# A change to a kernel

A Trainium2 kernel in raw Bass. Each change is traced through the code before it is run; then its result is given, and at the end why.

## The inputs

From the reference program:

~~~python
D_MODEL = 1024
BATCH = 1
SEQ = 1024
DEPTH = 1
HEAD_DIM = 64
N_HEADS_DIL = D_MODEL // (2 * HEAD_DIM)
N_HEADS_NA = D_MODEL // (2 * HEAD_DIM)
WIDTH_DIL = N_HEADS_DIL * HEAD_DIM
WIDTH_NA = N_HEADS_NA * HEAD_DIM
MIX_WIDTH = WIDTH_DIL + WIDTH_NA
DIL_PATTERNS = ((128, 1), (512, 4), (2048, 16))
DIL_BLOCK = 64
GRID_W = 64
NA_WIN_ROWS = 8
NA_WIN_COLS = 16
NA_Q_ROWS = 4
NA_Q_COLS = 16
NA_K_COLS = 32
N_GROUPS = 4
EXPERTS_PER_GROUP = 4
N_EXPERTS = N_GROUPS * EXPERTS_PER_GROUP
TOP_K_EXPERT = 2
D_EXPERT = 256
RMS_EPS = 1e-6
NEG_INF = -1e30
D_MIX = D_MODEL
EPS = 1e-6
GLA_HEADS = 4
GLA_DV_TOTAL = D_MIX // 2
GLA_DK_TOTAL = GLA_DV_TOTAL // 2
GLA_DK = GLA_DK_TOTAL // GLA_HEADS
GLA_DV = GLA_DV_TOTAL // GLA_HEADS
GLA_LOW_RANK = 16
GLA_GATE_NORM = 16.0
GLA_CHUNK = 64
S5_WIDTH = D_MIX // 4
S5_GROUP = 16
S5_GROUPS = S5_WIDTH // S5_GROUP
S5_STATE = 64
S5_DT_MIN = 1e-3
S5_DT_MAX = 1e-1
RG_WIDTH = D_MIX // 4
RG_HEADS = 4
RG_HEAD_DIM = RG_WIDTH // RG_HEADS
def setup_inputs(seed=0):
    out = dict(first_inputs(seed))
    for name, value in second_inputs(seed + 1).items():
        if name != "x":
            out[name + "_2"] = value
    return out
def setup_inputs(seed=0):
    import zlib
    import numpy as np
    out = dict(_drawn_inputs(seed))
    spreads = {}
    factors = {'b_group': 5.342,
     'b_router': 3.451,
     's5_lambda_re_2': 200.0,
     's5_lambda_im_2': 34.92,
     's5_log_dt_2': 30.344,
     's5_c_re_2': 21.416,
     's5_b_re_2': 8.0,
     's5_b_im_2': 8.0,
     's5_c_im_2': 8.0}
    for name, (base, spread) in spreads.items():
        noise = np.random.default_rng([zlib.crc32(name.encode()), seed]).standard_normal(out[name].shape)
        drawn = base * np.exp(spread * noise) if base else spread * noise
        out[name] = __import__('jax').numpy.asarray(drawn.astype(out[name].dtype))
    for name, factor in factors.items():
        out[name] = (out[name] * factor).astype(out[name].dtype)
    return out
~~~

## The kernel

This version passes the check below. Parts that the changes do not touch are left out, as marked.

~~~python
import concourse.bass as bass
from concourse import mybir
from contextlib import ExitStack
import numpy as np
P = 128
S = 1024
D = 1024
NT = D // P
HALF = 512
DH = 64
NH = 16
NEG = -1e30
EPS = 1e-6
SLOTS = 4
RING = 4
STRIP = 1920
NF, NI = 7 * P, 5 * P
N_EXP, N_GRP, EPG = 16, 4, 4
F_EXP = 256
NBLK = 2 * S // P + N_EXP - 1
XPG = 6
XBUF = 3
FF = 22
FF_GROUPS = [range(0, 6), range(6, 12), range(12, 18), range(18, FF)]
FF_KEEP = 7
FFN_STEPS = [("up", j) for j in FF_GROUPS[0]]
# ... lines 27 to 29 left out
CH = 64
GLA_STEPS = [("o", 0), ("o", 1), ("sum", 0), ("o", 2), ("root", 0), ("sum", 1), ("o", 3), ("root", 1), ("sum", 2),
             ("root", 2), ("sum", 3), ("root", 3)]
NCH = S // CH
PCOLS = {}
# ... lines 35 to 41 left out
MCOLS = {}
# ... lines 43 to 46 left out
NCOL = _at
def key_tiles(h, i):
    if h < 8:
        return 0, 8
    return (max(i - 2, 0), min(i + 3, 8)) if 2 <= i <= 5 else ((0, 4) if i < 2 else (4, 8))
def build(nc, xT, params, w_in, w_out, w_moe, w_in2, w_out2, w_up, w_down, dil_strip, na_strip, s5_b, s5_c, out):
    f32, i32, u32 = mybir.dt.float32, mybir.dt.int32, mybir.dt.uint32
    ALU, ACT, AX = mybir.AluOpType, mybir.ActivationFunctionType, mybir.AxisListType
    x_slots = nc.dram_tensor("x_slots", (NBLK * P, D), f32, kind="Internal").ap()
    y_slots = nc.dram_tensor("y_slots", (NBLK * P, D), f32, kind="Internal").ap()
    ctx = ExitStack()
    with ctx:
        def sb(name, shape, dt=f32):
            return ctx.enter_context(nc.sbuf_tensor(name, shape, dt))
        def sem(name):
            return ctx.enter_context(nc.semaphore(name))
        f32r = mybir.dt.float32r
        with ExitStack() as second:
            hTr = [second.enter_context(nc.sbuf_tensor(f"hT_part{t}", [P, S], f32r)) for t in range(NT)]
            Wr = [second.enter_context(nc.sbuf_tensor(f"work_part{t}", [P, S], f32r)) for t in range(37)]
        hT = sb("hT", [P, NT, S])
        W = sb("work", [P, 37, S])
        ring = sb("ring", [P, RING, NT * P])
        bT = W[:, 29:37, :]
        cst = sb("cst", [P, NCOL])
        small = sb("small", [P, 40, 8])
        s5p = sb("s5p", [P, 26, 8])
        sp4 = sb("sp4", [P, 2])
        epsc = sb("epsc", [P, 1])
        negm = sb("negm", [P, 4])
        den = sb("den", [P, 4])
        rden = sb("rden", [P, 4])
        zeros = sb("zeros", [P, NT])
        std = sb("std", [P, 4, NT])
        decay = sb("decay", [P, 2, NCH])
        PS = [ctx.enter_context(nc.psum_tensor(f"ps{i}", [P, S], f32)) for i in range(SLOTS)]
        BHI = [Wr[29 + t][:, :] for t in range(NT)]
        WHI, WLO = [Wr[25][:, :], Wr[27][:, :]], [Wr[26][:, :], Wr[28][:, :]]
        WHI_F = [a.bitcast(f32) for a in WHI]
        def par(name, c=0, n=1):
            return cst[:, PCOLS[name] + c:PCOLS[name] + c + n]
        def mat(name, c=0, n=P):
            return cst[:, MCOLS[name] + c:MCOLS[name] + c + n]
        ones, ident = mat("ones"), mat("ident")
        w_loaded = [sem(f"w_loaded{i}") for i in range(RING)]
        mm_done = sem("mm_done")
# ... lines 93 to 107 left out
        ysum_added = sem("ysum_added")
        out_stored = sem("out_stored")
        sq_ready, sq_used, std_ready, normed = sem("sq_ready"), sem("sq_used"), sem("std_ready"), sem("normed")
        eps_set = sem("eps_set")
        whi_ready, wlo_ready = sem("whi_ready"), sem("wlo_ready")
        xn_ready, xhi_ready, xlo_ready = sem("xn_ready"), sem("xhi_ready"), sem("xlo_ready")
        prod_ready, ffhi_ready = sem("prod_ready"), sem("ffhi_ready")
        qkv_ready, vT_ready = sem("qkv_ready"), sem("vT_ready")
        inverse_ready, root_spread = sem("inverse_ready"), sem("root_spread")
        scores_ready, exp_done, probs_ready, pT_ready, heads_done = (
            sem("scores_ready"), sem("exp_done"), sem("probs_ready"), sem("pT_ready"), sem("heads_done"))
        h_ready = sem("h_ready")
        gdiff_ready, gexp_done, tdiff_ready, texp_done = (
            sem("gdiff_ready"), sem("gexp_done"), sem("tdiff_ready"), sem("texp_done"))
        silu_ready = sem("silu_ready")
        in2_ready = sem("in2_ready")
        qz_ready, onep_ready, s5v_ready, pool_link, s5c_ready = (sem(n) for n in ("qz_ready", "onep_ready", "s5v_ready", "pool_link", "s5c_ready"))
        conv_ready, gates_ready, tanh_ready, root_ready, ggate_ready, rg_ready = (
            sem("conv_ready"), sem("gates_ready"), sem("tanh_ready"), sem("root_ready"), sem("ggate_ready"), sem("rg_ready"))
        s5b_ready, s5bT_ready, s5x_ready, s5y_ready, s5g_ready, s5s_ready, s5_ready = (
# ... lines 128 to 144 left out
        U_UP = U_OUT2 + 8
        split_units = list(range(0, U_IN2)) + list(range(U_UP, len(units)))
        split_of = {u: n for n, u in enumerate(split_units)}
        at = [0]
        def take(k):
            at[0] += k
            return at[0] - k
        norms = []
        sq_base = [0]
        emptied = {}
        def done(n):
            return n + 1 - sum((c["use"] < n) + (c["root_use"] < n) for c in norms)
        split_base = [0]
        xn_base = [0]
        def add_norm(src, gain, dst, scratch, tiles, use, root_use=None, parts=None):
            root_use = use + 1 if root_use is None else root_use
            norms.append(dict(src=src, gain=gain, dst=dst, scratch=scratch, tiles=tiles, use=use, sq0=sq_base[0],
                              index=len(norms), parts=parts, lo0=split_base[0], xn0=xn_base[0], root_use=root_use))
            xn_base[0] += tiles
            if parts:
                split_base[0] += tiles
            sq_base[0] += tiles
            emptied[use] = (std_ready, len(norms))
            emptied[root_use] = (xn_ready, xn_base[0])
            return norms[-1]
        Hp = [hT[:, t, :] for t in range(NT)]
        Bp = [bT[:, t, :] for t in range(NT)]
        Wp = [W[:, t, :] for t in range(29)]
        n_mix = add_norm(Hp, "norm_mix", (Wp[19:22] * 3)[0:8], Wp[22:25], 8, take(2),
                         parts=(BHI, [hTr[t][:, :] for t in range(NT)]))
        U_QKV = [take(1) for m in range(16)]
        U_VT, U_V = [], []
        for m in range(9):
            if m < 8:
                U_VT.append(take(1))
            if m >= 1:
                U_V.append(take(1))
        LAG_T, LAG_O = 2, 3
        NU = NH * NT
        use_s, use_t, use_o = {}, {}, {}
        for t in range(NU + LAG_O):
            if t < NU:
                use_s[t] = take(1)
            if 0 <= t - LAG_T < NU:
                use_t[t - LAG_T] = take(1)
            if 0 <= t - LAG_O < NU:
                use_o[t - LAG_O] = take(1)
        YHI, YLO = [Wr[t][:, :] for t in range(8)], [Wr[8 + t][:, :] for t in range(8)]
        n_dil = add_norm(Bp[0:4], "g_out", Bp[0:4], Wp[16:19], 4, take(1), at[0] + 1, parts=(YHI[0:4], YLO[0:4]))
        n_na = add_norm(Bp[4:8], "g_out", Bp[4:8], Wp[19:22], 4, take(1), at[0] + 1, parts=(YHI[4:8], YLO[4:8]))
        take(2)
        P_OUT = take(8)
        n_ffn = add_norm(Hp, "norm_ffn", Bp, Wp[19:22], 8, take(2))
        P_ROUTE = take(1)
        P_XTM = take(8)
        P_RANK = take(1)
        use_x, use_g, use_y, use_h = {}, {}, {}, {}
        for t in range(NBLK + 2):
            for lag, of in ((0, use_x), (1, use_g), (2, use_y), (1, use_h)):
                if 0 <= t - lag < NBLK:
                    of[t - lag] = take(1)
        P_YSUM = take(8)
        n_fin1 = add_norm(Hp, "norm_final", Hp, Wp[22:25], 8, take(2))
        n_att2 = add_norm(Hp, "attn_norm", Bp, Wp[22:25], 8, take(2))
        MAIN = [take(1) for _ in range(6)]
        P_S5T = take(2)
        P_RG, P_BU, P_CX = [], [], []
# ... lines 212 to 222 left out
        P_GLU = take(2)
        MAIN.append(take(1))
        n_rg = add_norm(Wp[2:4], "rg_norm", Wp[2:4], [Wp[19], Wp[20], Wp[23]], 2, take(1), at[0] + 3)
        n_s5 = add_norm(Wp[0:2], "s5_norm", Wp[0:2], [Wp[19], Wp[20], Wp[21]], 2, take(1), at[0] + 3)
        P_GK = take(2)
        take(2)
        MAIN += [take(1), take(1)]
        P_KLT = take(2)
        P_KV = take(8)
        P_SC = take(4)
        P_O, gla_sum, gla_root = {}, {}, {}
        for what, h in GLA_STEPS:
            {"o": P_O, "sum": gla_sum, "root": gla_root}[what][h] = take(1)
        n_gla = [add_norm([Wp[4 + h] if h < 2 else Wp[17 + h]], "gla_norm", [Bp[h]],
                          [Bp[4], None, Bp[5]] if h % 2 == 0 else [Wp[21], None, Wp[22]], 1, gla_sum[h], gla_root[h]) for h in range(4)]
        P_OUT2 = take(8)
        XLO = [Wr[t][:, :] for t in range(8)]
        n_mlp = add_norm(Hp, "mlp_norm", (Wp[19:22] * 3)[0:8], Wp[22:25], 8, take(2), parts=(BHI, XLO))
        P_UP, P_DOWN = {}, {}
        for what, i in FFN_STEPS:
# ... lines 243 to 247 left out
        FHI = [Wr[8 + i][:, :] for i in range(FF_KEEP)]
        FHI_F = [a.bitcast(f32) for a in FHI]
        FLO = [Wr[8 + FF_KEEP + i][:, :] for i in range(FF_KEEP)]
        n_fin2 = add_norm(Hp, "final_norm", Hp, Wp[22:25], 8, take(2))
        for m in range(16):
            emptied[U_QKV[m]] = (qkv_ready, m + 1)
        for m in range(8):
            emptied[U_VT[m]], emptied[U_V[m]] = (vT_ready, m + 1), (qkv_ready, 16 + m + 1)
        for u in range(NU):
            emptied[use_s[u]], emptied[use_t[u]], emptied[use_o[u]] = (scores_ready, u + 1), (pT_ready, u + 1), (heads_done, u + 1)
        emptied[P_ROUTE], emptied[P_RANK] = (gdiff_ready, 1), (rank_read, 1)
        for b in range(NBLK):
            emptied[use_x[b]], emptied[use_g[b]] = (xT_ready, b + 1), (up_ready, b + 1)
            emptied[use_h[b]], emptied[use_y[b]] = (hT_ready, b + 1), (y_ready, b + 1)
        for m in range(8):
            emptied[P_OUT + m] = (h_ready, m + 1)
            emptied[P_XTM + m] = (xtm_ready, m + 1)
            emptied[P_YSUM + m] = (ysum_ready, m + 1)
            emptied[P_OUT2 + m] = (h_ready, 8 + m + 1)
            for g in range(4):
                emptied[P_DOWN[g] + m] = (h_ready, 16 + 8 * g + m + 1)
            emptied[P_KV + m] = (state_ready, m + 1)
            emptied[P_BU[m]] = emptied[P_BU[m] + 1] = (s5in_ready, m + 1)
            emptied[P_CX[m]] = (s5y_ready, m + 1)
        for m in range(19):
            emptied[MAIN[m]] = (in2_ready, m + 1)
        for m in range(2):
            emptied[P_S5T + m] = (s5bT_ready, m + 1)
            emptied[P_GLU + m] = (s5s_ready, m + 1)
            emptied[P_GK + m] = (gk_biased, m + 1)
            emptied[P_KLT + m] = (klT_ready, m + 1)
        for m in range(4):
            emptied[P_RG[m]] = (gates_ready, m + 1)
            emptied[P_SC + m] = (intra_ready, m + 1)
            emptied[P_O[m]] = (o_ready, m + 1)
        for j in range(FF):
            emptied[P_UP[j]] = (conv1_ready, j + 1)
            emptied[P_UP[j] + 1] = (prod_ready, j + 1)
        unit_use = U_QKV + U_VT + [P_OUT + m for m in range(8)]
        unit_use += MAIN[0:16] + MAIN[17:19]
# ... lines 288 to 291 left out
        PG_U, PG_RX, PG_RG, PG_Q, PG_K, PG_V, PG_G = 0, 2, 4, 6, 8, 10, 14
        def pair(p0):
            return W[:, p0:p0 + 2, :]
        EC, ES, TA, TB = [Wp[19], Wp[21]], [Wp[20], Wp[22]], Wp[23], Wp[24]
        VR, VI, QA, QB = [Wp[25], Wp[10]], [Wp[26], Wp[11]], Wp[12], Wp[13]
        BT, YS = [Wp[27], Wp[28]], [Wp[4], Wp[5]]
        cmat = Wp[18][:, 0:512].rearrange("p (c j n) -> p c j n", c=2, j=8)
        block = ctx.enter_context(nc.Block())
        RV = {"L": (0, 160), "gd": (160, 32), "oh": (192, 32), "gm": (224, 8), "gw": (232, 8), "v4": (240, 32),
# ... lines 301 to 307 left out
        def R(name):
            a, n = RV[name]
            return routing[:, a:a + n]
        XB = [Wp[10], Wp[11]]
        XT = [Wp[12], Bp[6]]
        SG = [Wp[0][:, 0:F_EXP], Wp[0][:, F_EXP:2 * F_EXP]]
        HA = [Wp[0][:, 2 * F_EXP:3 * F_EXP], Wp[0][:, 3 * F_EXP:4 * F_EXP]]
        HAT = [Wp[1][:, 0:F_EXP], Wp[1][:, F_EXP:2 * F_EXP]]
        YB = [Wp[2], Wp[3], Wp[4]]
        xw = W[:, 13:13 + XBUF * XPG, :].rearrange("p a b -> p (a b)")
        YG = [Wp[13 + i] for i in range(4)]
        @block.sync
        def _(sp):
            def experts():
                for e in range(N_EXP):
                    if e == 0:
                        sp.wait_ge(mm_done, done(P_OUT + 7))
                        sp.wait_ge(heads_done, NU)
                    if e == 1:
                        sp.wait_ge(normed, n_ffn["index"] + 1)
# ... lines 328 to 359 left out
        STRIPS = [hT[:, 0:2, :].rearrange("p a b -> p (a b)")[:, 0:STRIP],
                  hT[:, 2:4, :].rearrange("p a b -> p (a b)")[:, 0:STRIP]]
        SB = [hT[:, 4, :], hT[:, 5, :], W[:, 24, :]]
        PT = [hT[:, 6, :], hT[:, 7, :]]
        @block.gpsimd
        def _(pool):
            pool.memset(epsc[:], EPS).then_inc(eps_set, 1)
            pool.memset(zeros[:], 0.0).then_inc(eps_set, 1)
            def split(n):
                u = split_units[n]
                cols = units[u].shape[-1]
                pool.wait_ge(w_loaded[u % RING], 16 * (u // RING + 1))
                if n >= 2:
                    pool.wait_ge(mm_done, done(unit_use[split_units[n - 2]]))
                w = ring[:, u % RING, 0:cols]
                pool.tensor_copy(WHI[n % 2][:, 0:cols], w).then_inc(whi_ready, 1)
                pool.wait_ge(whi_ready, n + 1)
                pool.tensor_tensor(WLO[n % 2][:, 0:cols], w, WHI_F[n % 2][:, 0:cols], ALU.subtract).then_inc(wlo_ready, 1)
# ... lines 378 to 381 left out
            for h in range(NH):
                if h >= 2:
                    pool.wait_ge(scores_ready, NT * (h - 1))
                if h < 8:
                    pool.dma_start(STRIPS[h % 2], dil_strip[h]).then_inc(strip_loaded[h % 2], 16)
# ... lines 387 to 390 left out
            split(25)
            pool.wait_ge(heads_done, NU)
            pool.dma_start(hT[:], xT).then_inc(x_again, 16)
            for n in range(26, 32):
# ... lines 395 to 420 left out
            def link(ins):
                links[0] += 1
                ins.then_inc(pool_link, 1)
                pool.wait_ge(pool_link, links[0])
# ... lines 425 to 439 left out
        def _(pe):
            def slot(n):
                if n >= SLOTS:
                    pe.wait_ge(*emptied[n - SLOTS])
                return PS[n % SLOTS]
            def unit(u):
                pe.wait_ge(w_loaded[u % RING], 16 * (u // RING + 1))
                return ring[:, u % RING, :]
            def column_tile(u, n, rhs, kt=NT):
                ps, w = slot(n), unit(u)
                for half in range(2):
                    for k in range(kt):
                        mm = pe.matmul(ps[:, half * HALF:(half + 1) * HALF], w[:, k * P:(k + 1) * P],
                                       rhs[k][:, half * HALF:(half + 1) * HALF], start=(k == 0), stop=(k == kt - 1))
                        if half == 1 and k == kt - 1:
                            mm.then_inc(mm_done, 1)
# ... lines 456 to 489 left out
            def token_tile(u, n, lhs):
                ps, w = slot(n), unit(u)
                for tt in range(NT):
                    for k in range(NT):
                        mm = pe.matmul(ps[:, tt * P:(tt + 1) * P], lhs[k][:, tt * P:(tt + 1) * P],
                                       w[:, k * P:(k + 1) * P], start=(k == 0), stop=(k == NT - 1))
                mm.then_inc(mm_done, 1)
            def norm_sum(c):
                ps = slot(c["use"])
                pe.matmul(ps[:, 0:NT], ones, zeros[:], start=True, stop=False)
                for t in range(c["tiles"]):
                    pe.wait_ge(sq_ready, c["sq0"] + t + 1)
                    for tt in range(NT):
                        mm = pe.matmul(ps[:, tt:tt + 1], c["scratch"][t % 2][:, tt * P:(tt + 1) * P], ones[:, 0:1],
                                       start=False, stop=(t == c["tiles"] - 1 and tt == NT - 1))
                    mm.then_inc(sq_used, 1)
            def norm_root(c):
                pe.wait_ge(inverse_ready, c["index"] + 1)
                ps = slot(c["root_use"])
                for half in range(2):
                    mm = pe.matmul(ps[:, half * HALF:(half + 1) * HALF], ones, c["scratch"][2][:, half * HALF:(half + 1) * HALF],
                                   start=True, stop=True)
                mm.then_inc(root_spread, 1)
            def norm(c):
                norm_sum(c)
                norm_root(c)
            pe.wait_ge(cst_loaded, 16)
            pe.wait_ge(eps_set, 2)
            norm(n_mix)
            first_pair(U_IN, U_QKV[0], U_QKV[1], BHI, xlo_ready, n_mix["lo0"], n_mix["parts"][1])
            for m in range(2, 16):
                parts_tile(U_IN + m, U_QKV[m], *n_mix["parts"])
            for m in range(9):
                if m < 8:
                    parts_tile(U_IN + 16 + m, U_VT[m], *n_mix["parts"])
                if m >= 1:
                    pe.wait_ge(vT_ready, m)
                    ps = slot(U_V[m - 1])
                    for tt in range(NT):
                        mm = pe.transpose(ps[:, tt * P:(tt + 1) * P], Wp[24][:, tt * P:(tt + 1) * P], ident)
                    mm.then_inc(mm_done, 1)
            def scores(u):
                h, i = u // NT, u % NT
                k0, k1 = key_tiles(h, i)
                ps = slot(use_s[u])
                r = slice((h % 2) * DH, (h % 2 + 1) * DH)
                q, k = Wp[h // 2][r, :], Wp[8 + h // 2][r, :]
                for c0 in range(k0 * P, k1 * P, HALF):
                    c1 = min(c0 + HALF, k1 * P)
                    mm = pe.matmul(ps[:, c0 - k0 * P:c1 - k0 * P], q[:, i * P:(i + 1) * P],
                                   k[:, c0:c1], start=True, stop=True)
                mm.then_inc(mm_done, 1)
            def turn(u):
                k0, k1 = key_tiles(u // NT, u % NT)
                pe.wait_ge(probs_ready, u + 1)
                ps = slot(use_t[u])
                for j in range(k1 - k0):
                    mm = pe.transpose(ps[:, j * P:(j + 1) * P], SB[u % 3][:, j * P:(j + 1) * P], ident)
                mm.then_inc(mm_done, 1)
            def mix(u):
                h = u // NT
                k0, k1 = key_tiles(h, u % NT)
                pe.wait_ge(pT_ready, u + 1)
                ps = slot(use_o[u])
                for j in range(k1 - k0):
                    mm = pe.matmul(ps[0:DH, 0:P], Wp[16 + k0 + j][:, h * DH:(h + 1) * DH],
                                   PT[u % 2][:, j * P:(j + 1) * P], start=(j == 0), stop=(j == k1 - k0 - 1))
                mm.then_inc(mm_done, 1)
            pe.wait_ge(qkv_ready, 24)
            for t in range(NU + LAG_O):
                if t < NU:
                    scores(t)
                if 0 <= t - LAG_T < NU:
                    turn(t - LAG_T)
                if 0 <= t - LAG_O < NU:
                    mix(t - LAG_O)
            norm_sum(n_dil)
            norm_sum(n_na)
            norm_root(n_dil)
            norm_root(n_na)
            first_pair(U_OUT, P_OUT, P_OUT + 1, YHI, xlo_ready, n_dil["lo0"], YLO)
            for m in range(2, 8):
                parts_tile(U_OUT + m, P_OUT + m, YHI, YLO)
            norm(n_ffn)
            pe.wait_ge(normed, n_ffn["index"] + 1)
            ps = slot(P_ROUTE)
            for tt in range(NT):
                for k in range(NT):
                    mm = pe.matmul(ps[:, tt * 20:(tt + 1) * 20], Bp[k][:, tt * P:(tt + 1) * P],
                                   mat("route", k * 20, 20), start=(k == 0), stop=(k == NT - 1))
            mm.then_inc(mm_done, 1)
            for tt in range(NT):
                ps = slot(P_XTM + tt)
                for k in range(NT):
                    mm = pe.transpose(ps[:, k * P:(k + 1) * P], Bp[k][:, tt * P:(tt + 1) * P], ident)
                mm.then_inc(mm_done, 1)
            pe.wait_ge(member_ready, 1)
            ps = slot(P_RANK)
            pe.matmul(ps[:, 0:P], mat("before"), R("member"), start=True, stop=True)
            pe.matmul(ps[:, HALF:HALF + P], ones, R("member"), start=True, stop=True).then_inc(mm_done, 1)
            pe.wait_ge(dispatch_ready, 1)
            pages = {}
            def block_x(b):
                pe.wait_ge(block_loaded[b % 2], 16 * (b // 2 + 1))
                ps = slot(use_x[b])
                for k in range(NT):
                    mm = pe.transpose(ps[:, k * P:(k + 1) * P], XB[b % 2][:, k * P:(k + 1) * P], ident)
                mm.then_inc(mm_done, 1)
            def block_g(b):
                pages[b] = pe.value_load(R("page_i")[0:1, b:b + 1].bitcast(i32), min_val=0, max_val=2 * XPG * S)
                pe.wait_ge(expert_loaded, pe.value_load(R("wait_i")[0:1, b:b + 1].bitcast(i32), min_val=1, max_val=N_EXP))
                pe.wait_ge(xT_ready, b + 1)
                ps = slot(use_g[b])
                for k in range(NT):
                    mm = pe.matmul(ps[:, 0:HALF], XT[b % 2][:, k * P:(k + 1) * P], xw[:, bass.ds(pages[b] + k * HALF, HALF)],
                                   start=(k == 0), stop=(k == NT - 1))
                mm.then_inc(mm_done, 1)
            def block_h(b):
                pe.wait_ge(up_ready, b + 1)
                ps = slot(use_h[b])
                for f in range(2):
                    mm = pe.transpose(ps[:, f * P:(f + 1) * P], HA[b % 2][:, f * P:(f + 1) * P], ident)
                mm.then_inc(mm_done, 1)
            def block_y(b):
                pe.wait_ge(hT_ready, b + 1)
                ps = slot(use_y[b])
                for half in range(2):
                    for f in range(2):
                        mm = pe.matmul(ps[:, half * HALF:(half + 1) * HALF], HAT[b % 2][:, f * P:(f + 1) * P],
                                       xw[:, bass.ds(pages[b] + 4 * S + f * S + half * HALF, HALF)], start=(f == 0), stop=(f == 1))
                mm.then_inc(mm_done, 1)
# ... lines 621 to 780 left out
        def _(act):
            links = [0]
            def link(ins):
                links[0] += 1
                ins.then_inc(act_link, 1)
                act.wait_ge(act_link, links[0])
            def norm_squares(c, gate=None):
                for t in range(c["tiles"]):
                    if gate is not None:
                        gate(t)
                    if c["sq0"] + t >= 2:
                        act.wait_ge(sq_used, c["sq0"] + t - 1)
                    act.activation(c["scratch"][t % 2], c["src"][t], ACT.Square).then_inc(sq_ready, 1)
            def norm_std(c):
                act.wait_ge(sq_used, c["sq0"] + c["tiles"])
                if c["index"] >= 4:
                    act.wait_ge(inverse_ready, c["index"] - 3)
                act.activation(std[:, c["index"] % 4, :], PS[c["use"] % SLOTS][:, 0:NT], ACT.Sqrt, bias=epsc[:],
                               scale=1.0 / (P * c["tiles"])).then_inc(std_ready, 1)
            def norm(c, gate=None):
                norm_squares(c, gate)
                norm_std(c)
            def norm_parts(c):
                for t in range(c["tiles"]):
                    act.wait_ge(xn_ready, c["xn0"] + t + 1)
                    act.activation(c["parts"][0][t], c["dst"][t], ACT.Copy).then_inc(xhi_ready, 1)
            act.wait_ge(eps_set, 1)
            def x_gate(t):
                if t % 2 == 0:
                    act.wait_ge(x_loaded[t // 2], 16)
# ... lines 811 to 813 left out
            for m in range(24):
                if m >= 16:
                    if m > 16:
                        act.wait_ge(mm_done, done(U_V[m - 17]))
                    act.wait_ge(mm_done, done(U_VT[m - 16]))
                    act.activation(Wp[24], PS[U_VT[m - 16] % SLOTS][:, :], ACT.Copy).then_inc(vT_ready, 1)
                n = U_QKV[m] if m < 16 else U_V[m - 16]
                act.wait_ge(mm_done, done(n))
# ... lines 822 to 824 left out
                else:
                    dst = W[:, 16:24, (m - 16) * P:(m - 15) * P]
                    src = ps[:, :].rearrange("p (a b) -> p a b", a=NT)
                act.activation(dst, src, ACT.Copy, scale=DH ** -0.5 if m < 8 else 1.0).then_inc(qkv_ready, 1)
            def expo(u):
                k0, k1 = key_tiles(u // NT, u % NT)
                act.wait_ge(scores_ready, u + 1)
                s = SB[u % 3][:, 0:(k1 - k0) * P]
                act.activation(s, s, ACT.Exp, bias=negm[:, u % 4:u % 4 + 1], scale=-1.0,
                               accum_out=den[:, u % 4:u % 4 + 1]).then_inc(exp_done, 1)
            def copy_pT(u):
                k0, k1 = key_tiles(u // NT, u % NT)
                n = use_t[u]
                act.wait_ge(mm_done, done(n))
                if u >= 2:
                    act.wait_ge(mm_done, done(use_o[u - 2]))
                act.activation(PT[u % 2][:, 0:(k1 - k0) * P], PS[n % SLOTS][:, 0:(k1 - k0) * P], ACT.Copy).then_inc(pT_ready, 1)
            for t in range(NU + LAG_T):
                if t < NU:
                    expo(t)
                if t >= LAG_T:
                    copy_pT(t - LAG_T)
            def heads_gate(t):
                act.wait_ge(heads_done, NU)
            norm(n_dil, heads_gate)
            norm(n_na, heads_gate)
            norm_parts(n_dil)
            norm_parts(n_na)
            def h_gate(t):
                act.wait_ge(h_ready, t + 1)
            norm(n_ffn, h_gate)
            act.wait_ge(gdiff_ready, 1)
            act.activation(R("gd"), R("gd"), ACT.Exp).then_inc(gexp_done, 1)
            act.wait_ge(tdiff_ready, 1)
            act.activation(R("d1"), R("d1"), ACT.Exp).then_inc(texp_done, 1)
            for tt in range(NT):
                act.wait_ge(mm_done, done(P_XTM + tt))
                act.activation(Wp[tt], PS[(P_XTM + tt) % SLOTS][:, :], ACT.Copy).then_inc(xtm_ready, 1)
            act.wait_ge(x_scattered, 16 * 2 * NT)
            def block_xT(b):
                act.wait_ge(mm_done, done(use_x[b]))
                if b >= 2:
                    act.wait_ge(mm_done, done(use_g[b - 2]))
                act.activation(XT[b % 2], PS[use_x[b] % SLOTS][:, :], ACT.Copy).then_inc(xT_ready, 1)
            def block_silu(b):
                act.wait_ge(mm_done, done(use_g[b]))
                if b >= 2:
                    act.wait_ge(up_ready, b - 1)
                act.activation(SG[b % 2], PS[use_g[b] % SLOTS][:, 0:F_EXP], ACT.Silu).then_inc(silu_ready, 1)
            def block_store(b):
                act.wait_ge(y_ready, b + 1)
                act.dma_start(y_slots[b * P:(b + 1) * P, :], YB[b % 3]).then_inc(y_stored[b % 3], 16)
# ... lines 877 to 880 left out
            def moe_gate(t):
                act.wait_ge(ysum_ready, NT)
            norm(n_fin1, moe_gate)
            def fin1_gate(t):
                act.wait_ge(xn_ready, n_fin1["xn0"] + t + 1)
# ... lines 886 to 891 left out
            def take_out(count=1):
                for _ in range(count):
# ... lines 894 to 902 left out
                    else:
                        act.wait_ge(s5g_ready, 2)
                        dst, src = Wp[5][0:16, :], ps[0:16, :]
                    act.activation(dst, src, ACT.Copy, scale=DH ** -0.5 if m in (6, 7) else 1.0).then_inc(in2_ready, 1)
            take_out(6)
            for c in range(2):
                act.wait_ge(mm_done, done(P_S5T + c))
                act.activation(BT[c], PS[(P_S5T + c) % SLOTS][:, :], ACT.Copy).then_inc(s5bT_ready, 1)
            for c in range(2):
                for gate in range(2):
# ... lines 913 to 936 left out
            def rg_gate(t):
                act.wait_ge(rg_ready, 2)
            norm_squares(n_rg, rg_gate)
            take_out(1)
            def s5_gate(t):
                act.wait_ge(s5_ready, 2)
# ... lines 943 to 960 left out
            for m in range(2):
                n = P_KLT + m
                act.wait_ge(mm_done, done(n))
                act.activation(Wp[21 + m], PS[n % SLOTS][:, :], ACT.Copy).then_inc(klT_ready, 1)
            for h in range(4):
                act.activation(Wp[PG_G + h], Wp[PG_G + h], ACT.Silu).then_inc(gsilu, 1)
            for h in range(5):
                if h < 4:
                    act.wait_ge(mm_done, done(P_O[h]))
                    if h >= 2:
                        act.wait_ge(mm_done, done(P_SC + 3))
                    act.activation(n_gla[h]["src"][0], PS[P_O[h] % SLOTS][:, :], ACT.Copy).then_inc(o_ready, 1)
                    act.wait_ge(o_ready, h + 1)
                    norm_squares(n_gla[h])
                if h >= 1:
                    norm_std(n_gla[h - 1])
            def out2_gate(t):
                act.wait_ge(h_ready, 8 + t + 1)
            norm(n_mlp, out2_gate)
            norm_parts(n_mlp)
            for j in range(FF):
# ... lines 982 to 990 left out
                if j >= FF_KEEP:
                    act.wait_ge(mm_done, done(P_DOWN[group_of[j - FF_KEEP]] + 7))
                act.activation(FHI[j % FF_KEEP], Wp[22 + j % 3], ACT.Copy).then_inc(ffhi_ready, 1)
            def down_gate(t):
                act.wait_ge(h_ready, 16 + 8 * 3 + t + 1)
            norm(n_fin2, down_gate)
        @block.vector
        def _(dve):
            links = [0]
            def link(ins):
                links[0] += 1
                ins.then_inc(dve_link, 1)
                dve.wait_ge(dve_link, links[0])
            def norm_inverse(c):
                r = std[:, c["index"] % 4, :]
                dve.wait_ge(std_ready, c["index"] + 1)
                link(dve.reciprocal(r, r))
                dve.tensor_tensor(c["scratch"][2].rearrange("p (t n) -> p t n", n=P), r.unsqueeze(2).to_broadcast([P, NT, P]),
                                  ident.unsqueeze(1).to_broadcast([P, NT, P]), ALU.mult).then_inc(inverse_ready, 1)
            def norm_apply(c):
                r = PS[c["root_use"] % SLOTS][:, :]
# ... lines 1012 to 1022 left out
                        dve.tensor_tensor(c["parts"][1][t - 1], c["dst"][t - 1], c["parts"][0][t - 1].bitcast(f32),
                                          ALU.subtract).then_inc(xlo_ready, 1)
# ... lines 1025 to 1028 left out
            def norm(c):
                norm_inverse(c)
                norm_apply(c)
# ... lines 1032 to 1035 left out
            def tmp():
                return small[:, free.pop(0), :]
            def ts(out, a, s1, s2, op0, op1=ALU.bypass):
                if s2 is None:
                    link(dve.tensor_scalar(out, a, s1, None, op0))
                else:
                    link(dve.tensor_scalar(out, a, s1, s2, op0, op1))
            def tt(out, a, b, op):
                link(dve.tensor_tensor(out, a, b, op))
            def tt_(out, a, b, op, signal=None):
                ins = dve.tensor_tensor(out, a, b, op)
                if signal is None:
                    link(ins)
                else:
                    ins.then_inc(signal, 1)
                    dve.wait_ge(signal, 1)
            def stt(out, a, s, b, op0, op1):
                link(dve.scalar_tensor_tensor(out=out, in0=a, scalar=s, in1=b, op0=op0, op1=op1))
            MAGIC = 12582912.0
# ... lines 1055 to 1072 left out
            def keep(n):
                del free[:]
                free.extend(range(n, 40))
# ... lines 1076 to 1096 left out
            def series(out, first, coefs):
                ts(out, x2, first, coefs[0], ALU.mult, ALU.add)
                for q in coefs[1:]:
                    tt(out, out, x2, ALU.mult)
                    ts(out, out, q, None, ALU.add)
# ... lines 1102 to 1154 left out
            def biased(u):
                h, i = u // NT, u % NT
                k0, k1 = key_tiles(h, i)
                nk = (k1 - k0) * P
                n = use_s[u]
                if i == 0:
                    dve.wait_ge(strip_loaded[h % 2], 16 * (h // 2 + 1))
                dve.wait_ge(mm_done, done(n))
                if u >= 3:
                    dve.wait_ge(mm_done, done(use_t[u - 3]))
                st = STRIPS[h % 2]
                if h < 8:
                    bias = st[:, 896 - P * i:896 - P * i + nk]
                elif 2 <= i <= 5:
                    bias = st[:, NF:NF + NI]
                else:
                    bias = st[:, (3 + k0 - i) * P:(3 + k0 - i) * P + nk]
                dve.tensor_tensor_reduce(out=SB[u % 3][:, 0:nk], in0=PS[n % SLOTS][:, 0:nk], in1=bias, scale=-1.0,
                                         scalar=3.0e38, op0=ALU.add, op1=ALU.min,
                                         accum_out=negm[:, u % 4:u % 4 + 1]).then_inc(scores_ready, 1)
            def scaled(u):
                k0, k1 = key_tiles(u // NT, u % NT)
                dve.wait_ge(exp_done, u + 1)
                rd = rden[:, u % 4:u % 4 + 1]
                link(dve.reciprocal(rd, den[:, u % 4:u % 4 + 1]))
                s = SB[u % 3][:, 0:(k1 - k0) * P]
                dve.tensor_scalar(s, s, rd, None, ALU.mult).then_inc(probs_ready, 1)
            def head_out(u):
                h, i = u // NT, u % NT
                n = use_o[u]
                r0 = (h % 2) * DH
                dve.wait_ge(mm_done, done(n))
                dve.tensor_copy(Bp[h // 2][r0:r0 + DH, i * P:(i + 1) * P], PS[n % SLOTS][0:DH, 0:P]).then_inc(heads_done, 1)
            for t in range(NU + LAG_O + 1):
                if t < NU:
                    biased(t)
                if 0 <= t - 1 < NU:
                    scaled(t - 1)
                if 0 <= t - LAG_O - 1 < NU:
                    head_out(t - LAG_O - 1)
            norm_inverse(n_dil)
            norm_inverse(n_na)
            norm_apply(n_dil)
            norm_apply(n_na)
            def add_to_h(n0, base):
                for m in range(8):
                    dve.wait_ge(mm_done, done(n0 + m))
                    dve.tensor_tensor(Hp[m], PS[(n0 + m) % SLOTS][:, :], Hp[m], ALU.add).then_inc(h_ready, 1)
# ... lines 1203 to 1205 left out
            def v3(name, n):
                return R(name).rearrange("p (t n) -> p t n", n=n)
            def bc(name, n):
                return R(name).unsqueeze(2).to_broadcast([P, NT, n])
# ... lines 1210 to 1216 left out
            def first_of_max(oh, vals, mx, t4):
                link(dve.tensor_tensor(v3(t4, 4), vals, bc(mx, 4), ALU.is_equal))
                link(dve.tensor_tensor(v3(t4, 4), v3(t4, 4), tie, ALU.mult))
                link(dve.tensor_reduce(R("tm"), v3(t4, 4), AX.X, ALU.max))
                link(dve.tensor_tensor(v3(oh, 4), v3(t4, 4), bc("tm", 4), ALU.is_equal))
# ... lines 1222 to 1246 left out
            def by_tile(name):
                return v3(name, 16)
# ... lines 1249 to 1285 left out
            def block_up(b):
                dve.wait_ge(silu_ready, b + 1)
                if b >= 2:
                    dve.wait_ge(mm_done, done(use_h[b - 2]))
                dve.tensor_tensor(HA[b % 2], PS[use_g[b] % SLOTS][:, F_EXP:2 * F_EXP], SG[b % 2], ALU.mult).then_inc(up_ready, 1)
            def block_hT(b):
                dve.wait_ge(mm_done, done(use_h[b]))
                if b >= 2:
                    dve.wait_ge(mm_done, done(use_y[b - 2]))
                dve.tensor_copy(HAT[b % 2], PS[use_h[b] % SLOTS][:, 0:F_EXP]).then_inc(hT_ready, 1)
            def block_y(b):
                dve.wait_ge(mm_done, done(use_y[b]))
                dve.sem_inc(blocks_done, 1)
                if b >= 3:
                    dve.wait_ge(y_stored[b % 3], 16 * (b // 3))
                dve.tensor_copy(YB[b % 3], PS[use_y[b] % SLOTS][:, :]).then_inc(y_ready, 1)
# ... lines 1302 to 1366 left out
            def s5_out(j):
                r = slice(32 * (j % 4), 32 * (j % 4) + 32)
                dve.wait_ge(mm_done, done(P_CX[j]))
                dve.tensor_tensor(YS[j // 4][r, :], PS[P_CX[j] % SLOTS][r, :], YS[j // 4][r, :], ALU.add).then_inc(s5y_ready, 1)
# ... lines 1371 to 1426 left out
            def chunks(ap):
                return ap.rearrange("p a (n c) -> p (a n) c", c=CH)
# ... lines 1429 to 1478 left out
            for h in range(4):
                norm_c = n_gla[h]
                norm(norm_c)
                dve.wait_ge(gsilu, h + 1)
                dve.tensor_tensor(Bp[h], Bp[h], Wp[PG_G + h], ALU.mult).then_inc(gla_ready, 1)
            add_to_h(P_OUT2, 8)
            norm(n_mlp)
# ... lines 1486 to 1503 left out
def dilated_strips():
    d = np.arange(STRIP)[None, :] - 896 - np.arange(P)[:, None]
    ad = np.abs(d)
    count = ((ad <= 64).astype(int) + ((d % 4 == 0) & (ad <= 256)) + (d % 16 == 0))
    base = np.where(count > 0, np.log(np.maximum(count, 1)), NEG)
    slopes = 2.0 ** -np.arange(1, 9)
    return np.stack([np.where(count > 0, base - s * ad, NEG) for s in slopes]).astype(np.float32)
def neighbourhood_strips(rpb):
    q, k = np.arange(P), np.arange(NF)
    qr, qc = (q // 64)[:, None], (q % 64)[:, None]
    kr, kc = (k // 64 - 6)[None, :], (k % 64)[None, :]
    dr, dc = kr - qr + 7, kc - qc + 15
    cs = np.clip(qc - 8, 0, 48)
    col_ok = (kc >= cs) & (kc < cs + 16)
    ok = col_ok & (dr >= 0) & (dr <= 14)
    full = np.where(ok, rpb[:, np.clip(dr, 0, 14), np.clip(dc, 0, 30)], np.float32(NEG))
    rows = (kr >= qr - 4) & (kr < qr + 4)
    inner = np.where(rows, full, np.float32(NEG))[:, :, P:P + NI]
    return np.ascontiguousarray(np.concatenate([full, inner], axis=2))
def column_units(w):
    k, m = w.shape
    return np.ascontiguousarray(w.reshape(k // P, P, m // P, P).transpose(2, 1, 0, 3).reshape(m // P, P, (k // P) * P))
def pack(i):
    f = np.float32
    def tiles(v):
        return np.asarray(v, f).reshape(-1, P).T
    x = np.asarray(i["x"])[0]
    cst = np.zeros((P, NCOL), f)
    def put(name, a, cols=PCOLS):
        a = np.asarray(a, f)
        cst[:a.shape[0], cols[name]:cols[name] + a.shape[1]] = a
    put("norm_mix", tiles(i["norm_mix_g"][0]))
    put("g_out", np.concatenate([tiles(i["g_out_dil"][0]), tiles(i["g_out_na"][0])], 1))
# ... lines 1537 to 1602 left out
def kernel(**inputs):
    import concourse.bacc as bacc
    from concourse.bass_utils import run_bass_kernel_spmd
    nc = bacc.Bacc("TRN2", target_bir_lowering=False, num_devices=1)
    arrays = pack({k: np.asarray(v) for k, v in inputs.items()})
    args = [nc.dram_tensor(k, a.shape, mybir.dt.from_np(a.dtype), kind="ExternalInput").ap() for k, a in arrays.items()]
    args.append(nc.dram_tensor("outT", (P, NT, S), mybir.dt.float32, kind="ExternalOutput").ap())
    build(nc, *args)
    r = run_bass_kernel_spmd(nc, [arrays], core_ids=[0])
    got = r.results[0]["outT"]
    return np.ascontiguousarray(got.transpose(1, 0, 2).reshape(D, S).T).reshape(1, S, D)
~~~

## The check

Each version is built for the chip and then run in the instruction-level simulator with its race detector on. The run must end, and the outputs must be finite and agree with the reference within bounds. A version can fail by a data race, a semaphore race, a deadlock, NaN or inf, wrong values, a read of memory that it has not written, or a refusal by the build. The simulator fills memory that was never written with NaN and refuses most reads of bytes that still belong to an earlier tile.

## Change 1, to the kernel above

~~~diff
--- before.py
+++ after.py
@@ -74,8 +74,8 @@
         sp4 = sb("sp4", [P, 2])
         epsc = sb("epsc", [P, 1])
         negm = sb("negm", [P, 4])
-        den = sb("den", [P, 4])
-        rden = sb("rden", [P, 4])
+        den = sb("den", [P, 8])
+        rden = sb("rden", [P, 8])
         zeros = sb("zeros", [P, NT])
         std = sb("std", [P, 4, NT])
         decay = sb("decay", [P, 2, NCH])
@@ -114,8 +114,8 @@
         prod_ready, ffhi_ready = sem("prod_ready"), sem("ffhi_ready")
         qkv_ready, vT_ready = sem("qkv_ready"), sem("vT_ready")
         inverse_ready, root_spread = sem("inverse_ready"), sem("root_spread")
-        scores_ready, exp_done, probs_ready, pT_ready, heads_done = (
-            sem("scores_ready"), sem("exp_done"), sem("probs_ready"), sem("pT_ready"), sem("heads_done"))
+        scores_ready, exp_done, pT_ready, heads_done, f_ready = (
+            sem("scores_ready"), sem("exp_done"), sem("pT_ready"), sem("heads_done"), sem("f_ready"))
         h_ready = sem("h_ready")
         gdiff_ready, gexp_done, tdiff_ready, texp_done = (
             sem("gdiff_ready"), sem("gexp_done"), sem("tdiff_ready"), sem("texp_done"))
@@ -181,17 +181,20 @@
                 U_V.append(take(1))
         LAG_T, LAG_O = 2, 3
         NU = NH * NT
-        use_s, use_t, use_o = {}, {}, {}
-        for t in range(NU + LAG_O):
+        LAG_F = 5
+        use_s, use_t, use_o, use_f = {}, {}, {}, {}
+        for t in range(NU + LAG_F):
             if t < NU:
                 use_s[t] = take(1)
             if 0 <= t - LAG_T < NU:
                 use_t[t - LAG_T] = take(1)
             if 0 <= t - LAG_O < NU:
                 use_o[t - LAG_O] = take(1)
-        YHI, YLO = [Wr[t][:, :] for t in range(8)], [Wr[8 + t][:, :] for t in range(8)]
-        n_dil = add_norm(Bp[0:4], "g_out", Bp[0:4], Wp[16:19], 4, take(1), at[0] + 1, parts=(YHI[0:4], YLO[0:4]))
-        n_na = add_norm(Bp[4:8], "g_out", Bp[4:8], Wp[19:22], 4, take(1), at[0] + 1, parts=(YHI[4:8], YLO[4:8]))
+            if NU - NT <= t - LAG_F:
+                use_f[t - LAG_F - (NU - NT)] = take(1)
+        YHI, YLO = [Wr[t][:, :] for t in range(8)], [Wr[t][:, :] for t in (15, 8, 9, 10, 11, 12, 13, 14)]
+        n_dil = add_norm(Wp[0:4], "g_out", Bp[0:4], Wp[16:19], 4, take(1), at[0] + 1, parts=(YHI[0:4], YLO[0:4]))
+        n_na = add_norm(Wp[4:7] + [Wp[14]], "g_out", Bp[4:8], Wp[19:22], 4, take(1), at[0] + 1, parts=(YHI[4:8], YLO[4:8]))
         take(2)
         P_OUT = take(8)
         n_ffn = add_norm(Hp, "norm_ffn", Bp, Wp[19:22], 8, take(2))
@@ -255,6 +258,8 @@
             emptied[U_VT[m]], emptied[U_V[m]] = (vT_ready, m + 1), (qkv_ready, 16 + m + 1)
         for u in range(NU):
             emptied[use_s[u]], emptied[use_t[u]], emptied[use_o[u]] = (scores_ready, u + 1), (pT_ready, u + 1), (heads_done, u + 1)
+        for i in range(NT):
+            emptied[use_f[i]] = (f_ready, i + 1)
         emptied[P_ROUTE], emptied[P_RANK] = (gdiff_ready, 1), (rank_read, 1)
         for b in range(NBLK):
             emptied[use_x[b]], emptied[use_g[b]] = (xT_ready, b + 1), (up_ready, b + 1)
@@ -541,7 +546,7 @@
                 mm.then_inc(mm_done, 1)
             def turn(u):
                 k0, k1 = key_tiles(u // NT, u % NT)
-                pe.wait_ge(probs_ready, u + 1)
+                pe.wait_ge(exp_done, u + 1)
                 ps = slot(use_t[u])
                 for j in range(k1 - k0):
                     mm = pe.transpose(ps[:, j * P:(j + 1) * P], SB[u % 3][:, j * P:(j + 1) * P], ident)
@@ -552,17 +557,25 @@
                 pe.wait_ge(pT_ready, u + 1)
                 ps = slot(use_o[u])
                 for j in range(k1 - k0):
-                    mm = pe.matmul(ps[0:DH, 0:P], Wp[16 + k0 + j][:, h * DH:(h + 1) * DH],
-                                   PT[u % 2][:, j * P:(j + 1) * P], start=(j == 0), stop=(j == k1 - k0 - 1))
+                    mm = pe.matmul(ps[:, 0:DH], PT[u % 2][:, j * P:(j + 1) * P], Wp[16 + k0 + j][:, h * DH:(h + 1) * DH],
+                                   start=(j == 0), stop=(j == k1 - k0 - 1))
+                mm.then_inc(mm_done, 1)
+            def turn_out(i):
+                pe.wait_ge(heads_done, NU - NT + i + 1)
+                ps = slot(use_f[i])
+                for k in range(NT):
+                    mm = pe.transpose(ps[:, k * P:(k + 1) * P], Bp[i][:, k * P:(k + 1) * P], ident)
                 mm.then_inc(mm_done, 1)
             pe.wait_ge(qkv_ready, 24)
-            for t in range(NU + LAG_O):
+            for t in range(NU + LAG_F):
                 if t < NU:
                     scores(t)
                 if 0 <= t - LAG_T < NU:
                     turn(t - LAG_T)
                 if 0 <= t - LAG_O < NU:
                     mix(t - LAG_O)
+                if NU - NT <= t - LAG_F:
+                    turn_out(t - LAG_F - (NU - NT))
             norm_sum(n_dil)
             norm_sum(n_na)
             norm_root(n_dil)
@@ -831,7 +844,7 @@
                 act.wait_ge(scores_ready, u + 1)
                 s = SB[u % 3][:, 0:(k1 - k0) * P]
                 act.activation(s, s, ACT.Exp, bias=negm[:, u % 4:u % 4 + 1], scale=-1.0,
-                               accum_out=den[:, u % 4:u % 4 + 1]).then_inc(exp_done, 1)
+                               accum_out=den[:, u % 8:u % 8 + 1]).then_inc(exp_done, 1)
             def copy_pT(u):
                 k0, k1 = key_tiles(u // NT, u % NT)
                 n = use_t[u]
@@ -839,13 +852,20 @@
                 if u >= 2:
                     act.wait_ge(mm_done, done(use_o[u - 2]))
                 act.activation(PT[u % 2][:, 0:(k1 - k0) * P], PS[n % SLOTS][:, 0:(k1 - k0) * P], ACT.Copy).then_inc(pT_ready, 1)
-            for t in range(NU + LAG_T):
+            def copy_f(i):
+                act.wait_ge(mm_done, done(use_f[i]))
+                ps = PS[use_f[i] % SLOTS]
+                act.activation(W[:, 0:7, i * P:(i + 1) * P], ps[:, 0:7 * P].rearrange("p (k n) -> p k n", n=P), ACT.Copy)
+                act.activation(Wp[14][:, i * P:(i + 1) * P], ps[:, 7 * P:8 * P], ACT.Copy).then_inc(f_ready, 1)
+            for t in range(NU + LAG_F):
                 if t < NU:
                     expo(t)
-                if t >= LAG_T:
+                if 0 <= t - LAG_T < NU:
                     copy_pT(t - LAG_T)
+                if NU - NT <= t - LAG_F:
+                    copy_f(t - LAG_F - (NU - NT))
             def heads_gate(t):
-                act.wait_ge(heads_done, NU)
+                act.wait_ge(f_ready, NT)
             norm(n_dil, heads_gate)
             norm(n_na, heads_gate)
             norm_parts(n_dil)
@@ -1172,24 +1192,16 @@
                 dve.tensor_tensor_reduce(out=SB[u % 3][:, 0:nk], in0=PS[n % SLOTS][:, 0:nk], in1=bias, scale=-1.0,
                                          scalar=3.0e38, op0=ALU.add, op1=ALU.min,
                                          accum_out=negm[:, u % 4:u % 4 + 1]).then_inc(scores_ready, 1)
-            def scaled(u):
-                k0, k1 = key_tiles(u // NT, u % NT)
-                dve.wait_ge(exp_done, u + 1)
-                rd = rden[:, u % 4:u % 4 + 1]
-                link(dve.reciprocal(rd, den[:, u % 4:u % 4 + 1]))
-                s = SB[u % 3][:, 0:(k1 - k0) * P]
-                dve.tensor_scalar(s, s, rd, None, ALU.mult).then_inc(probs_ready, 1)
             def head_out(u):
                 h, i = u // NT, u % NT
-                n = use_o[u]
-                r0 = (h % 2) * DH
-                dve.wait_ge(mm_done, done(n))
-                dve.tensor_copy(Bp[h // 2][r0:r0 + DH, i * P:(i + 1) * P], PS[n % SLOTS][0:DH, 0:P]).then_inc(heads_done, 1)
+                rd = rden[:, u % 8:u % 8 + 1]
+                dve.wait_ge(exp_done, u + 1)
+                link(dve.reciprocal(rd, den[:, u % 8:u % 8 + 1]))
+                dve.wait_ge(mm_done, done(use_o[u]))
+                dve.tensor_scalar(Bp[i][:, h * DH:(h + 1) * DH], PS[use_o[u] % SLOTS][:, 0:DH], rd, None, ALU.mult).then_inc(heads_done, 1)
             for t in range(NU + LAG_O + 1):
                 if t < NU:
                     biased(t)
-                if 0 <= t - 1 < NU:
-                    scaled(t - 1)
                 if 0 <= t - LAG_O - 1 < NU:
                     head_out(t - LAG_O - 1)
             norm_inverse(n_dil)
~~~

### Trace

1. The hunks in order:
 - `den` and `rden` grow from 4 to 8 columns.
 - `probs_ready` goes and `f_ready` comes.
 - The use numbering runs 133 trips and gains `use_f[0..7]`. `YLO` becomes tiles 15, 8..14. `n_dil` and `n_na` take `src` from Wp[0:4] and Wp[4:7]+Wp[14].
 - `emptied[use_f[i]]` is `(f_ready, i+1)`.
 - `turn` waits on `exp_done`; `mix` swaps its operands; `turn_out` is new on PE.
 - `expo` writes `den` modulo 8; `copy_f` is new on ACT; `heads_gate` waits on `f_ready`.
 - `scaled` goes; `head_out` normalises from PSUM into Bp[i].

2. Values.
 - `biased` stores -(s+b) and its minimum. `expo` gives exp(s - max), so every entry is at most 1 and `den` is at least 1.
 - `turn` puts keys on partitions. `mix` has stationary PT [128 keys, 128 queries] and moving V [128 keys, 64], so `ps[:, 0:DH]` is [128 queries, 64].
 - The sum is now a per-partition quantity, so `rd` [P,1] is the right divisor.
 - Column h*64+d of Bp[i] is the feature. `turn_out` block k gives features 128k..128k+127 on partitions, where the old code placed head 2k and 2k+1. Blocks 0..6 go to Wp[0..6] and block 7 to Wp[14], which matches the `src` lists. The arithmetic agrees.

3. Use order.
 - The numbering takes s, t, o, f in each trip. PE calls scores, turn, mix, turn_out in that order under the same conditions.
 - `use_f` starts at t=125 (i=0) and ends at t=132 (i=7). Each new use raises `mm_done` once, and `done` subtracts only norm uses. Counts stay aligned.

4. Can the new slots deadlock?
 - Trip 125 is s125, t123, o122, f0. f0 follows o121 in its slot and waits for heads_done 122. `head_out(121)` is in DVE trip 125 behind `biased(125)`, which needs s125, issued earlier in this same PE trip. `turn_out(0)` itself needs only 121.
 - Trip 126: s126 needs scores_ready 126. t124 needs pT_ready 124, from ACT trip 125 before `copy_f(0)`. o123 needs heads_done 123, behind `biased(126)` and hence s126, already issued. f1 needs f_ready 1, from `copy_f(0)`, whose f0 was issued in trip 125.
 - Trip 128 has t126, o125, f3, waiting on scores_ready 128, pT_ready 126 and heads_done 125. All come from earlier PE work.
 - Trip 129: t127 follows f2, and `copy_f(2)` is in ACT trip 127 after `expo(127)`. Trip 130: o127 follows f3, from ACT trip 128.
 - Trip 132: f7 follows f4 (f_ready 5) and waits for heads_done 128, from DVE trip 131.
 - The norm sums then follow o127 and f5, the roots f6 and f7. ACT runs trips 0..132, so all eight copies are issued. No cycle appears.

5. Is `den[u % 8]` overwritten before it is read? `expo(8)` waits for scores_ready 9, from `biased(8)` in DVE trip 8. `head_out(0)` ran in trip 4, and its `link(dve.reciprocal(...))` waited for completion. At u=127 the old reader is unit 119, in trip 123. Ordered.
 For `rden`, reciprocal(u) would overwrite what tensor_scalar(u-8) reads. PE has meanwhile waited on heads_done for uses four slots back, and DVE has waited on `mm_done` after that. Eight trips is about 24 uses, so the chain covers it.

6. What did removing `scaled` take away?
 - Its exp_done wait shielded `negm` and SB. `biased(u)` waits for `mm_done` of `use_t[u-3]`. That turn waited for exp_done u-2, so `expo(u-3)` and `expo(u-4)` have finished. SB[u%3] and negm[u%4] are both free.
 - `turn` reads SB after ACT's in-place exponential, by `pe.wait_ge(exp_done, u + 1)`. DVE no longer touches those bytes there.

7. `head_out` on DVE has one PSUM tensor input, an SBUF pointer scalar and an SBUF output. That is legal, since the Trainium skill's PSUM page limits VectorE to one PSUM tensor input. The scalar is the same-engine hazard that the VectorE page measures as stale without a semaphore; `link` supplies the wait between reciprocal and use.
 Bp[i] held BHI from `n_mix`. PE waits for qkv_ready 24 before any scores, so those reads are past.

8. Does `turn_out(i)` read a complete Bp[i]? Its last writer is unit 120+i (head 15), and the wait is `NU - NT + i + 1` = 121+i. Earlier heads have lower counts. No later unit writes Bp[i].

9. `copy_f` overwrites Wp[0..6] and Wp[14] while scores might still run. At trip 125 the live head is 15: q is Wp[7], k is Wp[15]. Wp[6] and Wp[14] belong to heads 12 and 13, finished at unit 111. PE matmuls complete in program order, and `copy_f` waits for the later `done(use_f[i])`. Wp[7] and Wp[15] are the two that must be spared, and they are.
 The access `W[:, 0:7, i*P:(i+1)*P]` keeps partitions in dim 0 and is [128, 7, 128] on both sides.

10. The first activation in `copy_f` raises nothing; only the second raises `f_ready`. Could PE reuse the slot, or `norm_squares` read Wp[0], too early? Both sit on one ACT queue, which the Trainium skill's PSUM page calls strict FIFO; it does not spell out completion order between two ACTIVATEs. For an in-order streaming engine the second's completion follows the first's last write. For the read of Wp[0] by `norm_squares`, later copies and waits on ACT separate i=0..6 further; only i=7 is tight there. This remains a small doubt.

11. The aliased norms.
 - `norm_squares` writes scratch Wp[16], Wp[17], Wp[19] and Wp[20], which are V tiles, after f_ready 8, which implies f7 and so every earlier mix.
 - ACT finishes both norms' squares before `norm_parts(n_dil)` writes Wr[0..3]. Each Wr[t] waits for xn_ready of tile t, by which `src[t]` has been consumed.
 - n_dil's low parts go to Wr[15], 8, 9, 10, and n_na's to 11, 12, 13, 14. Only the last low part hits Wp[14], the source of n_na tile 3. The shown subtract consumes `dst` and the high part of that tile, so it comes after that tile is normalised. With the old order, YLO[6] would have been Wr[14]; the rotation avoids it.
 - Bp as `dst` is written after `norm_root`, which PE issues after all `turn_out` reads. The body of `norm_apply` is partly left out, but `n_mix` already runs it with parts and distinct src and dst.

12. Other waits on heads_done. Pool reloads hT after NU: SB, PT and the strips are dead by then, since `head_out(127)` follows mix 127, and turn_out reads only Bp and ident. SP's first expert also waits for P_OUT+7, so Wp[14] as YLO[7] is spent. The output projection reads `YLO` by list position, so the rotation reaches PE consistently. The semaphore count is unchanged, and `den` and `rden` together grow by 32 bytes per partition.

13. Weighing: no fault was found. The riskiest new access is `copy_f` writing Wp[0:7] and Wp[14] during the last head, closed by `act.wait_ge(mm_done, done(use_f[i]))` together with head 15 living in Wp[7] and Wp[15]. The remaining doubt is the unsignalled first activation of `copy_f` and the unseen lines. The forecast is that the version passes.

Verdict before the run: it passes the check (chance of passing: 88 in 100).

### Result

The version passed the check.

## Why change 1 passed

A near version failed with a data race:

~~~text
RaceCondition: Single-core race (core 0)
WRITE(work) without proper synchronization with prior op READ(work_part27) which is Pool instruction #76, but this WRITE is only synchronized with Pool instructions through #55.
Prior Instruction I-717 :  PL TensorTensor wait:S[whi_ready]>=26 out=[dt.float32r@work_part28_set:[[1024, 128], [1, 1024]]] in=[dt.float32@ring_set+1024:[[4096, 128], [1, 1024]], dt.float32@work_part27_set:[[1024, 128], [1, 1024]]] op=AluOpType.subtract  update:S[wlo_ready]++1
[cut]
~~~

From that version to this one:

~~~diff
--- before.py
+++ after.py
@@ -193,7 +193,7 @@
             if NU - NT <= t - LAG_F:
                 use_f[t - LAG_F - (NU - NT)] = take(1)
-        YHI, YLO = [Wr[t][:, :] for t in range(8)], [Wr[8 + t][:, :] for t in range(8)]
+        YHI, YLO = [Wr[t][:, :] for t in range(8)], [Wr[t][:, :] for t in (15, 8, 9, 10, 11, 12, 13, 14)]
         n_dil = add_norm(Wp[0:4], "g_out", Bp[0:4], Wp[16:19], 4, take(1), at[0] + 1, parts=(YHI[0:4], YLO[0:4]))
-        n_na = add_norm(Wp[4:7] + [Wp[27]], "g_out", Bp[4:8], Wp[19:22], 4, take(1), at[0] + 1, parts=(YHI[4:8], YLO[4:8]))
+        n_na = add_norm(Wp[4:7] + [Wp[14]], "g_out", Bp[4:8], Wp[19:22], 4, take(1), at[0] + 1, parts=(YHI[4:8], YLO[4:8]))
         take(2)
         P_OUT = take(8)
@@ -857,5 +857,5 @@
                 ps = PS[use_f[i] % SLOTS]
                 act.activation(W[:, 0:7, i * P:(i + 1) * P], ps[:, 0:7 * P].rearrange("p (k n) -> p k n", n=P), ACT.Copy)
-                act.activation(Wp[27][:, i * P:(i + 1) * P], ps[:, 7 * P:8 * P], ACT.Copy).then_inc(f_ready, 1)
+                act.activation(Wp[14][:, i * P:(i + 1) * P], ps[:, 7 * P:8 * P], ACT.Copy).then_inc(f_ready, 1)
             for t in range(NU + LAG_F):
                 if t < NU:
~~~

Two placements carry the risk: the eighth feature tile, and the low parts that later land on it.

`copy_f` runs while head 15's scores may still be in flight. Head 15 reads `Wp[7]` and `Wp[15]`. `Wp[14]` is the key tile of heads 12 and 13, last read at unit 111, and `act.wait_ge(mm_done, done(use_f[i]))` comes after that on the in-order PE.

The near version put the tile in `Wp[27]`, which is `WHI[1]`. Pool runs `split(25)` before `pool.wait_ge(heads_done, NU)`. For n = 25 the subtract waits `whi_ready` >= 26 and reads `work_part27`, exactly the prior instruction in the message. No wait of ACT there follows that subtract (the message has the write synchronized with Pool only through #55), so the write was unordered; the writer is likely the second activation of `copy_f`. It would also overwrite split weights awaiting use (not run). `Wp[14]` is outside `WHI` and `WLO`.

Moving the source to `Wp[14]` collides with the old `YLO[6]`, which was `Wr[14]`. The rotated list makes `Wr[14]` the last low part, so it is written after n_na tile 3 has been read (the loop in `norm_apply` is partly left out).

The rule, that every cross-engine overwrite needs a semaphore after the last reader, comes from the message and the Trainium skill's architecture page.

On a chip. No chip run of this version is shown, and a pass in the simulator leaves that open.

The trace in hindsight. The forecast was right. Step 9 decided it, showing `Wp[14]` dead after unit 111; step 11 added why the `YLO` rotation is needed. The recounted numbers hold: 133 trips, f0 at trip 125, f7 behind f4, `den` reuse at eight units, 32 bytes of growth in `den` and `rden` together.

Step 9 tested only PE readers of `Wp[14]`. It did not check Pool's split buffers, tiles 25 to 28, which is where the near version broke. Step 11 rests partly on the left-out `norm_apply`.

Step 10's doubt about the unsignalled first activation is settled for the checker only.

To carry over. When a change parks new data in an existing work tile, list every alias of that tile and each engine that uses it at that moment, including a prefetch another engine issues before its own wait; then check later writers of the tile against its new last read.
